# A change to a kernel

A Trainium2 kernel in Tile for eight cores. Each change is traced through the code before it is run; then its result is given, and at the end why.

## The inputs

From the reference program:

~~~python
D_MODEL = 1024
BATCH = 1
SEQ = 512
DEPTH = 1
DA_HEADS = 8
DA_HEAD_DIM = 64
DA_V_DIM = 2 * DA_HEAD_DIM
DA_QK = DA_HEADS * 2 * DA_HEAD_DIM
DA_WIDTH = DA_HEADS * DA_V_DIM
DN_HEADS = 8
DN_KEY_DIM = 128
DN_VAL_DIM = 128
DN_QK = DN_HEADS * DN_KEY_DIM
DN_WIDTH = DN_HEADS * DN_VAL_DIM
DN_CONV = 4
DN_CHUNK = 64
MEM_LEN = 256
CA_HEADS = 4
CA_HEAD_DIM = 256
CA_WIDTH = CA_HEADS * CA_HEAD_DIM
N_BRANCH = 3
BRANCH_WIDTH = 1024
D_FF = 4 * D_MODEL
REL_BUCKETS = 32
REL_MAX_EXACT = 16
REL_MAX_DIST = 128
Q_BLOCK = 128
EPS = 1e-6
IN_SPLITS = (DA_QK, DA_QK, DA_WIDTH,
             DN_QK, DN_QK, DN_WIDTH, DN_WIDTH,
             DN_HEADS, DN_HEADS,
             CA_WIDTH,
             N_BRANCH * D_MODEL)
IN_WIDTH = sum(IN_SPLITS)
SPLIT_IDX = tuple(int(i) for i in np.cumsum(IN_SPLITS)[:-1])
kernel_name = "hybrid_diffattn_gdn_memxattn_gated_merge"
_drawn_inputs = setup_float32
def setup_float32(seed: int = 0) -> dict:
    key = jax.random.key(0)
    ks = jax.random.split(key, 24)
    nrm = jax.random.normal
    f32 = jnp.float32
    return {
        "x": nrm(ks[0], (BATCH, SEQ, D_MODEL), f32),
        "mem": nrm(ks[1], (BATCH, MEM_LEN, D_MODEL), f32),
        "rel_bias": 0.5 * nrm(ks[2], (REL_BUCKETS, DA_HEADS), f32),
        "w_in": nrm(ks[3], (DEPTH, D_MODEL, IN_WIDTH), f32) * D_MODEL ** -0.5,
        "conv_w": nrm(ks[4], (DEPTH, DN_CONV, 2 * DN_QK + DN_WIDTH), f32) * DN_CONV ** -0.5,
        "dn_a_log": jnp.log(jax.random.uniform(ks[5], (DEPTH, DN_HEADS), f32, 1.0, 16.0)),
        "dn_dt_bias": 0.1 * nrm(ks[6], (DEPTH, DN_HEADS), f32),
        "dn_norm_g": 1.0 + 0.1 * nrm(ks[7], (DEPTH, DN_VAL_DIM), f32),
        "da_lambda": 0.1 * nrm(ks[8], (DEPTH, 4, DA_HEAD_DIM), f32),
        "da_subln_g": 1.0 + 0.1 * nrm(ks[9], (DEPTH, DA_V_DIM), f32),
        "mem_norm_g": 1.0 + 0.1 * nrm(ks[10], (DEPTH, D_MODEL), f32),
        "w_mem_kv": nrm(ks[11], (DEPTH, D_MODEL, 2 * CA_WIDTH), f32) * D_MODEL ** -0.5,
        "w_branch": nrm(ks[12], (DEPTH, N_BRANCH, BRANCH_WIDTH, D_MODEL), f32) * BRANCH_WIDTH ** -0.5,
        "w_out": nrm(ks[13], (DEPTH, D_MODEL, D_MODEL), f32) * D_MODEL ** -0.5,
        "ln_mix_pre": 1.0 + 0.1 * nrm(ks[14], (DEPTH, D_MODEL), f32),
        "ln_mix_post": 1.0 + 0.1 * nrm(ks[15], (DEPTH, D_MODEL), f32),
        "ln_ff_pre": 1.0 + 0.1 * nrm(ks[16], (DEPTH, D_MODEL), f32),
        "ln_ff_post": 1.0 + 0.1 * nrm(ks[17], (DEPTH, D_MODEL), f32),
        "w_ff1": nrm(ks[18], (DEPTH, D_MODEL, D_FF), f32) * D_MODEL ** -0.5,
        "w_ff2": nrm(ks[19], (DEPTH, D_FF, D_MODEL), f32) * D_FF ** -0.5,
    }
def setup_float32(seed=0):
    import zlib
    import numpy as np
    out = dict(_drawn_inputs(seed))
    spreads = {}
    factors = {'dn_dt_bias': 36.675,
     'mem_norm_g': 4.746,
     'dn_a_log': 3.177,
     'dn_norm_g': 4.55,
     'da_subln_g': 2.768}
    for name, (base, spread) in spreads.items():
        noise = np.random.default_rng([zlib.crc32(name.encode()), seed]).standard_normal(out[name].shape)
        drawn = base * np.exp(spread * noise) if base else spread * noise
        out[name] = __import__('jax').numpy.asarray(drawn.astype(out[name].dtype))
    for name, factor in factors.items():
        out[name] = (out[name] * factor).astype(out[name].dtype)
    return out
def setup_inputs():
    return {k: jnp.asarray(v).astype(jnp.bfloat16) for k, v in setup_float32(0).items()}
~~~

## The kernel

This version passes the check below. Parts that the changes do not touch are left out, as marked.

~~~python
import math
from contextlib import ExitStack
import numpy as np
import ml_dtypes
import concourse.bass as bass
from concourse import mybir
F32 = mybir.dt.float32
BF = mybir.dt.bfloat16
AF = mybir.ActivationFunctionType
OP = mybir.AluOpType
AX = mybir.AxisListType
ALL8 = ("core_a", "core_b", "hbm")
GROUP = [list(range(8))]
EPS = 1e-6
START_WARM = 40
WARM = 52
NEG = -1e30
SYNC = mybir.DependencyInfo(mybir.DependencyClass.Sync, mybir.DependencyReason.DATA)
LEVELS = (1, 2, 4, 8, 16, 32, 64)
def input_shard_spec():
    return {
        "rel_bias": (None, ALL8),
        "dn_a_log": (None, ALL8),
        "dn_dt_bias": (None, ALL8),
        "w_ff1": (None, None, ALL8),
    }
def _bucket_of(dist):
    d = np.maximum(dist, 1).astype(np.float32)
    large = 16 + (np.log(d / np.float32(16)) / np.float32(np.log(8.0)) * np.float32(16)).astype(np.int32)
    large = np.minimum(large, 31)
    return np.where(dist < 16, dist, large)
def _consts():
    bf = ml_dtypes.bfloat16
    ident = np.eye(128, dtype=np.float32)
# ... lines 35 to 55 left out
def kernel(tc, ins, outs):
    nc = tc.nc
    V, S, G, PE, SP = nc.vector, nc.scalar, nc.gpsimd, nc.tensor, nc.sync
# ... lines 59 to 65 left out
    with ExitStack() as ctx:
        wp = ctx.enter_context(tc.tile_pool(name="wp", bufs=1))
        tp = ctx.enter_context(tc.tile_pool(name="tp", bufs=2))
        PSUM = bass.MemoryType.PSUM
        ps = ctx.enter_context(tc.tile_pool(name="ps", bufs=1, space=PSUM))
        p1 = ExitStack()
        sb = p1.enter_context(tc.tile_pool(name="sb", bufs=1))
        def W(shape, name, dt=BF, tag=None):
            return wp.tile(shape, dt, name=name, tag=tag or name)
        def B(shape, name, dt=BF):
            return sb.tile(shape, dt, name=name, tag=name)
        cnt = [0]
        def T(shape, name, dt=F32, bufs=2):
            cnt[0] += 1
            return tp.tile(shape, dt, name=f"{name}_{cnt[0]}", tag=name, bufs=bufs)
        NB = {"pd": 3, "pa": 2, "pw": 1, "pc": 1, "pg": 1}
        def P(shape, dt=F32, tag="pd"):
            cnt[0] += 1
            return ps.tile(shape, dt, name=f"{tag}_{cnt[0]}", tag=tag, bufs=NB[tag])
        ident = W([128, 128], "ident")
        S.dma_start(out=ident[:], in_=ident_d[:, :])
        rows_a = W([8, 128], "rows_a")
        S.dma_start(out=rows_a[:, :], in_=ins["ln_mix_pre"][0].rearrange("(k p) -> k p", p=128))
# ... lines 89 to 92 left out
        w_in = ins["w_in"][0].rearrange("(k p) n -> p k n", p=128)
        def load_cols(name, off, tag, n=128, mult=128):
            t = W([128, 8, n], name, tag=tag)
            SP.dma_start(out=t[:], in_=w_in[:, :, bass.ds(pid * mult + off, n)])
            return t
# ... lines 98 to 108 left out
        G.dma_start(out=oh[:], in_=oh_d[:, :])
        rel33 = W([33, 1], "rel33")
        V.memset(rel33[32:33, :], 1.0)
        G.dma_start(out=rel33[0:32, :], in_=ins["rel_bias"][:, :])
        G.dma_start(out=rows[0:8, :], in_=ins["mem_norm_g"][0].rearrange("(k p) -> k p", p=128))
        G.dma_start(out=rows[8:16, :], in_=ins["ln_ff_pre"][0].rearrange("(k p) -> k p", p=128))
        G.dma_start(out=rows[16:17, :], in_=ins["da_subln_g"][:, :])
        G.dma_start(out=rows[17:18, :], in_=ins["dn_norm_g"][:, :])
        G.dma_start(out=rows[30:38, :], in_=ins["ln_mix_post"][0].rearrange("(k p) -> k p", p=128))
        G.dma_start(out=rows[38:46, :], in_=ins["ln_ff_post"][0].rearrange("(k p) -> k p", p=128))
        alog = B([128, 1], "alog")
        G.dma_start(out=alog[:], in_=ins["dn_a_log"][0].partition_broadcast(128))
        dtb = B([128, 1], "dtb")
        G.dma_start(out=dtb[:], in_=ins["dn_dt_bias"][0].partition_broadcast(128))
        upper = B([128, 128], "upper", F32)
        G.dma_start(out=upper[:], in_=upper_d[:, :])
        pack = W([128, 10 * 128], "pack")
        G.dma_start(out=pack[:], in_=pack_d[:, :])
        lamv = W([128, 256], "lamv")
        G.dma_start(out=lamv[:], in_=ins["da_lambda"][0].flatten().partition_broadcast(128))
# ... lines 129 to 144 left out
        wbr = ins["w_branch"][0].rearrange("i (k p) n -> i p k n", p=128)
        w_br = [None, None, None]
        ts = [W([128, 2, 1024], f"w_bra{k}", tag=f"b{k}") for k in range(4)]
        for k in range(4):
# ... lines 149 to 155 left out
        for k in range(8):
            t = W([128, 1024], f"w_brb{k}", tag=f"s{4 + k}")
            SP.dma_start(out=t[:], in_=wbr[1, :, k, :])
            w_br[1].append(t[:])
        w_out = W([128, 8, 1024], "w_out")
        w_ov = ins["w_out"][0].rearrange("(k p) n -> p k n", p=128)
# ... lines 162 to 167 left out
        S.preload_act_table_set("natural_log_exp_and_others")
        def warm(after, n):
            with tc.issue_after(after.ins):
                for _ in range(n):
                    PE.matmul(warm_ps[0][:, 0:128], lhsT=onesb[:], rhs=onesb[:], start=True, stop=True)
        mhalf = W([128, 8], "mhalf", F32)
        V.memset(mhalf[:], -0.5)
        epsb = W([128, 3], "epsb", F32)
        V.memset(epsb[:, 2:3], math.log(EPS))
        V.memset(epsb[:, 0:1], EPS)
        V.memset(epsb[:, 1:2], 4 * EPS)
        ones32 = B([128, 128], "ones32", F32)
        V.memset(ones32[:], 1.0)
        onesb = W([128, 128], "onesb")
        V.memset(onesb[:], 1.0)
        warm_ps = [P([128, 512], tag="pc")]
        for _ in range(START_WARM):
            PE.matmul(warm_ps[0][:, 0:128], lhsT=onesb[:], rhs=onesb[:], start=True, stop=True)
        def rsqrt(out, in_, scale, eps, n, tag="rsq_d"):
            t = T([128, 8], tag)
            V.tensor_scalar(out=t[:, 0:n], in0=in_, scalar1=float(scale), scalar2=float(eps), op0=OP.mult, op1=OP.add)
            return G.tensor_tensor(out=out, in0=t[:, 0:n], in1=mhalf[:, 0:n], op=OP.pow)
        def rsqrt_act(out, in_, scale, bias):
            S.activation(out=out, in_=in_, func=AF.Ln, scale=float(scale), bias=bias)
            return S.activation(out=out, in_=out, func=AF.Exp, scale=-0.5)
        pca_ps = P([128, 8], BF, tag="pa")
        PE.transpose(pca_ps[:, :], rows_a[:, :], ident[0:8, 0:8])
        pca = W([128, 8], "pca", F32)
        V.tensor_copy(out=pca[:], in_=pca_ps[:, :])
        ssx = W([128, 4], "ssx", F32)
        rx = W([128, 4], "rx", F32)
        xn = x_sb
        xT = [W([128, 512], f"xT{k}") for k in range(8)]
        trs = [P([128, 2, 512], BF, tag="pd" if k < 3 else "pg") for k in range(4)]
        for t in range(4):
            junk = T([128, 1024], "junk", BF)
            if t % 2 == 0:
                S.activation(out=junk[:], in_=x_sb[t][:], func=AF.Square, accum_out=ssx[:, t:t + 1])
            else:
                V.scalar_tensor_tensor(out=junk[:], in0=x_sb[t][:], scalar=1.0, in1=x_sb[t][:], op0=OP.mult,
                                       op1=OP.mult, accum_out=ssx[:, t:t + 1])
            rsqrt_act(rx[:, t:t + 1], ssx[:, t:t + 1], 1.0 / 1024, epsb[:, 0:1])
            V.tensor_scalar(out=xn[t][:], in0=x_sb[t][:], scalar1=rx[:, t:t + 1], scalar2=None, op0=OP.mult)
            for k in range(8):
                PE.transpose(trs[k // 2][:, k % 2, t * 128:(t + 1) * 128], xn[t][:, k * 128:(k + 1) * 128], ident[:])
        urow = W([1, 640], "urow")
        pr = P([128, 512], tag="pw")
        PE.matmul(pr[0:1, :], lhsT=rel33[:], rhs=oh[:, 0:512], start=True, stop=True)
        S.activation(out=urow[:, 0:512], in_=pr[0:1, :], func=AF.Copy)
        pr = P([128, 128], tag="pa")
        PE.matmul(pr[0:1, :], lhsT=rel33[:], rhs=oh[:, 512:640], start=True, stop=True)
        S.activation(out=urow[:, 512:640], in_=pr[0:1, :], func=AF.Copy)
        R = W([128, 512], "R")
        ua = urow[:]
        toep = bass.AP(tensor=ua.tensor, offset=ua.offset, ap=[[ua.ap[0][0], 1], [1, 128], [1, 512]])
        G.dma_start(out=R[:], in_=toep)
        for k in range(8):
            if k % 2 == 0:
                vx = V.tensor_scalar(out=xT[k][:], in0=trs[k // 2][:, 0, :], scalar1=pca[:, k:k + 1], scalar2=None,
                                     op0=OP.mult)
            else:
                sx = S.activation(out=xT[k][:], in_=trs[k // 2][:, 1, :], func=AF.Copy, scale=pca[:, k:k + 1])
        def proj(w, lo=0, tag="pg", inst=False):
            p = P([128, 512], tag=tag)
            for k in range(8):
                i = PE.matmul(p[:], lhsT=w[:, k, lo:lo + 128], rhs=xT[k][:], start=k == 0, stop=k == 7)
            return (p, i) if inst else p
        late_start = ExitStack()
        late_start.enter_context(tc.issue_after(vx.ins))
        late_start.enter_context(tc.issue_after(sx.ins))
        pcb_ps = P([128, 64], BF, tag="pa")
        PE.transpose(pcb_ps[:, 0:46], rows[:, :], ident[0:46, 0:46])
        pcb = W([128, 46], "pcb", F32)
        V.tensor_copy(out=pcb[:], in_=pcb_ps[:, 0:46])
        V.tensor_copy(out=wtm[:, :, 256:257], in_=wba[:, :, bass.ds(pidv, 1)])
        V.tensor_copy(out=wtm[:, :, 257:258], in_=wba[:, :, bass.ds(pidv + 8, 1)])
# ... lines 244 to 254 left out
        S.activation(out=xc[0][:, 3:515], in_=p[:], func=AF.Copy)
# ... lines 256 to 265 left out
        V.tensor_scalar(out=ba[:, 1, :], in0=ba[:, 1, :], scalar1=dtb[:, 0:1], scalar2=None, op0=OP.add)
        absba = B([128, 8], "absba", F32)
        baf = ba[:].rearrange("p a b -> p (a b)")
        V.scalar_tensor_tensor(out=absba[:], in0=baf, scalar=-1.0, in1=baf, op0=OP.mult, op1=OP.max)
        ealog = B([128, 1], "ealog", F32)
        S.activation(out=ealog[:], in_=alog[:], func=AF.Exp)
        eba = B([128, 8], "eba", F32)
        S.activation(out=eba[:], in_=absba[:], func=AF.Exp, scale=-1.0)
        lnba = B([128, 8], "lnba", F32)
        lni = S.activation(out=lnba[:], in_=eba[:], func=AF.Ln, bias=1.0)
        with tc.issue_after(lni.ins):
            S.preload_act_table_set("exp_and_others")
        lnb = B([128, 4], "lnb", F32)
        V.scalar_tensor_tensor(out=lnb[:], in0=ba[:, 0, :], scalar=0.0, in1=lnba[:, 0:4], op0=OP.min, op1=OP.subtract)
        g = B([128, 4], "g", F32)
        V.scalar_tensor_tensor(out=g[:], in0=ba[:, 1, :], scalar=0.0, in1=lnba[:, 4:8], op0=OP.max, op1=OP.add)
        V.tensor_scalar(out=g[:], in0=g[:], scalar1=ealog[:, 0:1], scalar2=-1.0, op0=OP.mult, op1=OP.mult)
        late_start.close()
        p, pqi = proj(w_q, tag="pd", inst=True)
        vz = S.activation(out=xc[1][:, 3:515], in_=p[:], func=AF.Copy)
        gp = P([128, 16])
        PE.matmul(gp[:, 0:4], lhsT=upper[:], rhs=g[:], start=True, stop=True)
        PE.matmul(gp[:, 4:8], lhsT=ones32[:], rhs=g[:], start=True, stop=True)
        gcl = B([128, 8], "gcl", F32)
        V.tensor_copy(out=gcl[:], in_=gp[:, 0:8])
        gcol, glast = gcl[:, 0:4], gcl[:, 4:8]
        sc_in = B([128, 16], "sc_in", F32)
        V.tensor_copy(out=sc_in[:, 0:8], in_=gcl[:])
        V.tensor_tensor(out=sc_in[:, 8:12], in0=glast, in1=gcol, op=OP.subtract)
        V.tensor_tensor(out=sc_in[:, 12:16], in0=gcol, in1=lnb[:], op=OP.add)
        sce = B([128, 20], "sce", F32)
        S.activation(out=sce[:, 0:16], in_=sc_in[:], func=AF.Exp)
        S.activation(out=sce[:, 16:20], in_=lnb[:], func=AF.Exp)
        e_g, e_last, e_tail, e_bg, beta = (sce[:, 4 * i:4 * i + 4] for i in range(5))
        ngcol = B([128, 4], "ngcol", F32)
        V.tensor_scalar(out=ngcol[:], in0=gcol, scalar1=-1.0, scalar2=None, op0=OP.mult)
        gbc = B([128, 4, 128], "gbc", F32)
        G.tensor_copy(out=gbc[:], in_=g[:].unsqueeze(2).to_broadcast([128, 4, 128]))
# ... lines 304 to 307 left out
        gl = B([128, 4, 128], "gl", F32)
        V.tensor_tensor(out=gl[:], in0=gr[:], in1=mask_l.unsqueeze(1).to_broadcast([128, 4, 128]), op=OP.add)
        V.tensor_tensor(out=ga[:], in0=gr[:], in1=mask_a.unsqueeze(1).to_broadcast([128, 4, 128]), op=OP.add)
        e1, e3 = ga, gl
        def bc(a):
            return a.unsqueeze(2).to_broadcast([128, 4, 128])
        hi = []
        def conv(s):
            p = P([128, 4, 128])
            for t in range(4):
                for j in range(4):
                    PE.matmul(p[:, t, :], lhsT=xc[s][:, t * 128 + j:t * 128 + j + 128], rhs=dg[s][:, j, :],
                              start=j == 0, stop=j == 3)
            th = T([128, 4, 128], "th")
            S.activation(out=th[:], in_=p[:], func=AF.Tanh, scale=0.5)
            h = B([128, 4, 128], f"h{s}")
            hi.append(V.scalar_tensor_tensor(out=h[:], in0=th[:], scalar=1.0, in1=p[:], op0=OP.add, op1=OP.mult))
            return h
        rqk = B([128, 2, 4], "rqk", F32)
        ssqk = B([128, 2, 4], "ssqk", F32)
        def l2hat(h, i):
            sqt = T([128, 4, 128], "sqt", bufs=1)
            if i == 0:
                V.tensor_tensor(out=sqt[:], in0=h[:], in1=h[:], op=OP.mult)
                V.tensor_reduce(out=ssqk[:, i, :], in_=sqt[:], axis=AX.X, op=OP.add)
            else:
                for c in range(4):
                    S.activation(out=sqt[:, c, :], in_=h[:, c, :], func=AF.Square, accum_out=ssqk[:, i, c:c + 1])
            pw = rsqrt(rqk[:, i, :], ssqk[:, i, :], 1.0 if i == 0 else 128.0, 4 * EPS if i == 0 else 512 * EPS, 4)
            return pw
        def hat(h, i):
            ht = B([128, 4, 128], f"hat{i}")
            V.tensor_tensor(out=ht[:], in0=h[:], in1=bc(rqk[:, i, :]), op=OP.mult)
            return ht
        def tr4(src, name, eng):
            p = P([128, 4, 128], BF)
            for c in range(4):
                PE.transpose(p[:, c, :], src[:, c, :], ident[:])
            o = B([128, 4, 128], name)
            if eng == 0:
                V.tensor_copy(out=o[:], in_=p[:])
            else:
                S.activation(out=o[:], in_=p[:], func=AF.Copy)
            return o
        hk = conv(0)
        for c in range(4):
            S.activation(out=e3[:, c, :], in_=gl[:, c, :], func=AF.Exp, scale=-1.0, bias=sc_in[:, 12 + c:13 + c])
        l2hat(hk, 0)
        khat = hat(hk, 0)
        p = proj(w_v, tag="pg")
        S.activation(out=xc[2][:, 3:515], in_=p[:], func=AF.Copy)
        hq = conv(1)
        pw = l2hat(hq, 1)
        ssm = W([128, 2], "ssm", F32)
        rm = W([128, 2], "rm", F32)
        mn = mem_sb
        for t in range(2):
            junk = T([128, 1024], "junk", BF)
            S.activation(out=junk[:], in_=mem_sb[t][:], func=AF.Square, accum_out=ssm[:, t:t + 1])
        rsqrt(rm[:], ssm[:], 1.0 / 1024, EPS, 2, "rsq_m")
        kT = tr4(khat, "kT", 0)
        p = P([128, 4, 128])
# ... lines 370 to 372 left out
        V.scalar_tensor_tensor(out=negL[:], in0=p[:], scalar=-1.0, in1=e3[:], op0=OP.mult, op1=OP.mult)
        xi = []
        XX = [B([128, 2, 2, 128], f"XX{h}") for h in range(2)]
        def x_init():
            idb = ident[:].unsqueeze(1).to_broadcast([128, 2, 128])
            for hh in range(2):
                p = P([128, 2, 128])
                for c in range(2):
                    PE.matmul(p[:, c, :], lhsT=nls[0][:, hh * 2 + c, :], rhs=ident[:], start=True, stop=True)
                V.tensor_tensor(out=XX[hh][:, 0], in0=p[:], in1=idb, op=OP.add)
                xi.append(V.tensor_tensor(out=XX[hh][:, 1], in0=nls[0][:, hh * 2:hh * 2 + 2, :], in1=idb, op=OP.add))
        nls = []
        for li in range(len(LEVELS)):
            t = B([128, 4, 128], f"nl{li}")
            with tc.issue_after(pw.ins):
                nli = (V if li < 3 else G).tensor_tensor(out=t[:], in0=negL[:],
                                                         in1=lvm[li].unsqueeze(1).to_broadcast([128, 4, 128]), op=OP.mult)
            if li == 1:
                x_init()
            nls.append(t)
        def part(ap, s, odd):
            return ap.rearrange("p c (b two s) -> p (c b) two s", two=2, s=s)[:, :, odd, :]
        def level(li):
            s = LEVELS[li]
            nb = 64 // s
# ... lines 398 to 422 left out
        V.tensor_scalar(out=nbg[:], in0=e_bg, scalar1=-1.0, scalar2=None, op0=OP.mult)
        hb = B([128, 4], "hb", F32)
        V.tensor_scalar(out=hb[:], in0=beta, scalar1=0.5, scalar2=None, op0=OP.mult)
# ... lines 426 to 431 left out
        G.tensor_tensor(out=qd[:], in0=qhat[:], in1=bc(e_g), op=OP.mult)
        vk = B([128, 4, 256], "vk")
        with tc.issue_after(nli.ins):
            G.tensor_tensor(out=vk[:, :, 128:256], in0=khat[:], in1=bc(nbg[:]), op=OP.mult)
            G.tensor_tensor(out=vk[:, :, 0:128], in0=hv[:], in1=bc(hb[:]), op=OP.mult)
        kt = B([128, 4, 128], "kt")
        with tc.issue_after(nli.ins):
            G.tensor_tensor(out=kt[:], in0=khat[:], in1=bc(e_tail), op=OP.mult)
        qT = tr4(qhat, "qT", 1)
# ... lines 441 to 444 left out
        V.tensor_tensor(out=aT[:], in0=p[:], in1=e1[:], op=OP.mult)
# ... lines 446 to 448 left out
        thz = T([128, 4, 128], "th")
        S.activation(out=thz[:], in_=zf[:], func=AF.Tanh, scale=0.5)
        sz = B([128, 4, 128], "sz", F32)
        G.tensor_tensor(out=thz[:], in0=thz[:], in1=zf[:], op=OP.mult)
        G.tensor_tensor(out=sz[:], in0=thz[:], in1=zf[:], op=OP.add)
        level(6)
        last_act = []
        gth = [W([128, 512], f"gth{i}") for i in range(3)]
        def gate(i, tag):
            p = proj(w_g[i], tag=tag)
            last_act.append(S.activation(out=gth[i][:], in_=p[:], func=AF.Tanh, scale=0.5))
        uw = B([128, 4, 256], "uw")
        for hh in range(2):
# ... lines 462 to 464 left out
            if hh == 0:
                V.tensor_copy(out=uw[:, 0:2, :], in_=p[:])
            else:
                S.activation(out=uw[:, 2:4, :], in_=p[:], func=AF.Copy)
        sbf = [B([128, 128], f"sbf{c}") for c in range(3)]
        sf = B([128, 128], "sf", F32)
        sp0 = P([128, 128])
        PE.matmul(sp0[:], lhsT=kt[:, 0, :], rhs=uw[:, 0, 0:128], start=True, stop=True)
        V.tensor_copy(out=sbf[0][:], in_=sp0[:])
        V.tensor_copy(out=sf[:], in_=sp0[:])
# ... lines 475 to 477 left out
        amT = B([128, 2, 128], "amT")
        S.activation(out=amT[:], in_=am[:], func=AF.Copy)
        for c in (1, 2):
            p = P([128, 128])
            PE.matmul(p[:], lhsT=kt[:, c, :], rhs=uw[:, c, 0:128], start=True, stop=False)
            PE.matmul(p[:], lhsT=amT[:, c - 1, :], rhs=sbf[c - 1][:], start=False, stop=True)
            V.scalar_tensor_tensor(out=sbf[c][:], in0=sf[:], scalar=e_last[:, c:c + 1], in1=p[:], op0=OP.mult, op1=OP.add)
            if c < 2:
                V.scalar_tensor_tensor(out=sf[:], in0=sf[:], scalar=e_last[:, c:c + 1], in1=p[:], op0=OP.mult, op1=OP.add)
        gate(0, "pg")
        qe = P([128, 3, 128])
        for c in (1, 2, 3):
            PE.matmul(qe[:, c - 1, :], lhsT=uw[:, c, 128:256], rhs=aT[:, c, :], start=True, stop=True)
        qeT = B([128, 3, 128], "qeT")
        V.tensor_tensor(out=qeT[:], in0=qe[:], in1=qdT[:, 1:4, :], op=OP.add)
        ybT = W([128, 512], "ybT")
        sso = W([128, 4], "sso", F32)
        ro = B([128, 4], "ro", F32)
        gdn = B([128, 1], "gdn", F32)
        V.tensor_scalar(out=gdn[:], in0=pcb[:, 17:18], scalar1=0.5, scalar2=None, op0=OP.mult)
        po = P([128, 4, 128])
        for c in range(4):
            PE.matmul(po[:, c, :], lhsT=aT[:, c, :], rhs=uw[:, c, 0:128], start=True, stop=c == 0)
            if c > 0:
                PE.matmul(po[:, c, :], lhsT=qeT[:, c - 1, :], rhs=sbf[c - 1][:], start=False, stop=True)
        for c in range(4):
            jk = T([128, 128], "jk", BF)
            S.activation(out=jk[:], in_=po[:, c, :], func=AF.Square, accum_out=sso[:, c:c + 1])
        oz32 = T([128, 4, 128], "sqt", bufs=1)
        V.tensor_tensor(out=oz32[:], in0=po[:], in1=sz[:], op=OP.mult)
        rsqrt(ro[:], sso[:], 1.0 / 128, EPS, 4)
        oz = sb.tile([128, 4, 128], BF, name="oz", tag="hat1")
        V.tensor_tensor(out=oz[:], in0=oz32[:], in1=bc(ro[:]), op=OP.mult)
        gate(1, "pd")
        pt = P([128, 4, 128], BF)
        for c in range(4):
            PE.transpose(pt[:, c, :], oz[:, c, :], ident[:])
        S.activation(out=ybT[:], in_=pt[:].rearrange("p a b -> p (a b)"), func=AF.Copy, scale=gdn[:, 0:1])
        p1.close()
        late = ctx.enter_context(tc.tile_pool(name="late", bufs=1, reuse_waits="tile"))
        late_tiles = [late.tile([128, 2, 1024], BF, name=f"w2e{i}", tag=f"w2e{i}") for i in range(8)]
        ordered = tc.issue_after(hi[1].ins)
        ordered.__enter__()
        lam_t = T([128, 128], "lam_t", bufs=1)
        lam_s = W([128, 2], "lam_s", F32)
        V.tensor_tensor(out=lam_t[:].rearrange("p (a b) -> p a b", a=2),
                        in0=lamv[:].rearrange("p (a c b) -> p a c b", a=2, c=2)[:, :, 0, :],
                        in1=lamv[:].rearrange("p (a c b) -> p a c b", a=2, c=2)[:, :, 1, :], op=OP.mult)
        V.tensor_reduce(out=lam_s[:], in_=lam_t[:].rearrange("p (a b) -> p a b", a=2), axis=AX.X, op=OP.add)
        lam_e = W([128, 2], "lam_e", F32)
        S.activation(out=lam_e[:], in_=lam_s[:], func=AF.Exp)
        lam_neg = W([128, 1], "lam_neg", F32)
        V.scalar_tensor_tensor(out=lam_neg[:], in0=lam_e[:, 1:2], scalar=-0.2, in1=lam_e[:, 0:1], op0=OP.add,
                               op1=OP.subtract)
        ordered.__exit__(None, None, None)
        qz = W([128, 2, 512], "qz")
        V.memset(qz[:], 0.0)
        p = proj(w_daq, tag="pa")
        S.activation(out=qz[0:64, 0, :], in_=p[0:64, :], func=AF.Copy)
        S.activation(out=qz[64:128, 1, :], in_=p[64:128, :], func=AF.Copy)
        kda = W([128, 512], "kda")
        p = proj(w_dak, tag="pa")
        S.activation(out=kda[:], in_=p[:], func=AF.Copy)
        yaT = W([128, 512], "yaT")
        gsub = W([128, 1], "gsub", F32)
        V.tensor_scalar(out=gsub[:], in0=pcb[:, 16:17], scalar1=0.8, scalar2=None, op0=OP.mult)
        ssa = W([128, 4], "ssa", F32)
        ra = W([128, 4], "ra", F32)
        for qb in (3, 2, 1, 0):
            kc = (qb + 1) * 128
            pps, sms = [], []
            for m in range(2):
                sp_ = P([128, 512], tag="pa")
                PE.matmul(sp_[:, 0:kc], lhsT=qz[:, m, qb * 128:(qb + 1) * 128], rhs=kda[:, 0:kc], start=True, stop=False)
                lo = max(kc - 256, 0)
                PE.matmul(sp_[:, lo:kc], lhsT=anti, rhs=R[:, 512 - kc + lo:512], start=False, stop=True)
                mx = T([128, 1], f"mx{m}")
                V.tensor_reduce(out=mx[:], in_=sp_[:, 0:kc], axis=AX.X, op=OP.max)
                V.tensor_scalar(out=mx[:], in0=mx[:], scalar1=-0.125, scalar2=None, op0=OP.mult)
                pp = T([128, 512], f"pp{m}", BF)
                sm = T([128, 1], f"sm{m}")
                last_act.append(S.activation(out=pp[:, 0:kc], in_=sp_[:, 0:kc], func=AF.Exp, scale=0.125, bias=mx[:],
                                             accum_out=sm[:]))
                pps.append(pp)
                sms.append(sm)
            c1 = T([128, 1], "c1")
            V.reciprocal(out=c1[:], in_=sms[1][:])
            V.scalar_tensor_tensor(out=c1[:], in0=c1[:], scalar=lam_neg[:, 0:1], in1=sms[0][:], op0=OP.mult, op1=OP.mult)
            z2 = T([128, 1], "z2")
            V.scalar_tensor_tensor(out=z2[:], in0=sms[0][:], scalar=EPS, in1=sms[0][:], op0=OP.mult, op1=OP.mult)
            ww = T([128, 512], "ww", BF)
            V.scalar_tensor_tensor(out=ww[:, 0:kc], in0=pps[1][:, 0:kc], scalar=c1[:], in1=pps[0][:, 0:kc], op0=OP.mult,
                                   op1=OP.add)
            work = P([128, 512], tag="pw")
            pt = work[:, 0:256].bitcast(BF)
            for kb in range(qb + 1):
                PE.transpose(pt[:, kb * 128:(kb + 1) * 128], ww[:, kb * 128:(kb + 1) * 128], ident[:])
            wTd = T([128, 512], "wTd", BF)
            V.tensor_copy(out=wTd[:, 0:kc], in_=pt[:, 0:kc])
            po = work[:, 256:384]
            for kb in range(qb + 1):
                PE.matmul(po, lhsT=wTd[:, kb * 128:(kb + 1) * 128], rhs=vda[:, kb, :], start=kb == 0, stop=kb == qb)
            jk = T([128, 128], "jka", BF)
            S.activation(out=jk[:], in_=po, func=AF.Square, accum_out=ssa[:, qb:qb + 1])
            V.scalar_tensor_tensor(out=z2[:], in0=ssa[:, qb:qb + 1], scalar=1.0 / 128, in1=z2[:], op0=OP.mult, op1=OP.add)
            G.tensor_tensor(out=ra[:, qb:qb + 1], in0=z2[:], in1=mhalf[:, 0:1], op=OP.pow)
            on = T([128, 128], "on", BF)
            V.tensor_scalar(out=on[:], in0=po, scalar1=ra[:, qb:qb + 1], scalar2=None, op0=OP.mult)
            pt = work[:, 384:448].bitcast(BF)
            PE.transpose(pt, on[:], ident[:])
            yai = S.activation(out=yaT[:, qb * 128:(qb + 1) * 128], in_=pt, func=AF.Copy, scale=gsub[:, 0:1])
        for t in range(2):
            V.tensor_scalar(out=mn[t][:], in0=mem_sb[t][:], scalar1=rm[:, t:t + 1], scalar2=None, op0=OP.mult)
        mT = W([128, 8, 256], "mT", tag="q3")
        for kk in range(2):
            tr = P([128, 4, 256], BF, tag="pc")
            for j in range(4):
                for t in range(2):
                    k = kk * 4 + j
                    PE.transpose(tr[:, j, t * 128:(t + 1) * 128], mn[t][:, k * 128:(k + 1) * 128], ident[:])
            for j in range(4):
                k = kk * 4 + j
                S.activation(out=mT[:, k, :], in_=tr[:, j, :], func=AF.Copy, scale=pcb[:, k:k + 1])
        mkT = W([128, 2, 256], "mkT")
        p = P([128, 2, 256], tag="pc")
        for j in range(2):
            for k in range(8):
                PE.matmul(p[:, j, :], lhsT=w_mk[:, k, j * 128:(j + 1) * 128], rhs=mT[:, k, :], start=k == 0, stop=k == 7)
        S.activation(out=mkT[:], in_=p[:], func=AF.Copy)
        mv = W([128, 2, 128], "mv")
        p = P([128, 2, 128], tag="pc")
        for j in range(2):
            for k in range(8):
                PE.matmul(p[:, j, :], lhsT=mT[:, k, j * 128:(j + 1) * 128], rhs=w_mv[:, k, :], start=k == 0, stop=k == 7)
        S.activation(out=mv[:], in_=p[:], func=AF.Copy)
        cqT = [W([128, 512], f"cqT{j}") for j in range(2)]
        for j in range(2):
            p = proj(w_cq, j * 128)
            S.activation(out=cqT[j][:], in_=p[:], func=AF.Copy)
        pn = W([128, 4, 256], "pn")
        for tt in range(2):
            p = P([128, 2, 256], tag="pc" if tt == 0 else "pd")
            for j in range(2):
                t = tt * 2 + j
                for kd in range(2):
                    PE.matmul(p[:, j, :], lhsT=cqT[kd][:, t * 128:(t + 1) * 128], rhs=mkT[:, kd, :], start=kd == 0,
                              stop=kd == 1)
            mx = T([128, 2], "mxc")
            V.tensor_reduce(out=mx[:], in_=p[:], axis=AX.X, op=OP.max)
            V.tensor_scalar(out=mx[:], in0=mx[:], scalar1=-0.0625, scalar2=None, op0=OP.mult)
            sm = T([128, 2], "smc")
            pc = T([128, 2, 256], "pc", BF, bufs=1)
            for j in range(2):
                last_act.append(S.activation(out=pc[:, j, :], in_=p[:, j, :], func=AF.Exp, scale=0.0625,
                                             bias=mx[:, j:j + 1], accum_out=sm[:, j:j + 1]))
            V.reciprocal(out=sm[:], in_=sm[:])
            for j in range(2):
                V.tensor_scalar(out=pn[:, tt * 2 + j, :], in0=pc[:, j, :], scalar1=sm[:, j:j + 1], scalar2=None, op0=OP.mult)
        gate(2, "pg")
        pt = P([128, 2, 512], BF, tag="pc")
        for mb in range(2):
            for t in range(4):
                PE.transpose(pt[:, mb, t * 128:(t + 1) * 128], pn[:, t, mb * 128:(mb + 1) * 128], ident[:])
        pcT = W([128, 2, 512], "pcT")
        V.tensor_copy(out=pcT[:, 0], in_=pt[:, 0])
        S.activation(out=pcT[:, 1], in_=pt[:, 1], func=AF.Copy)
        p = P([128, 512], tag="pc")
        for mb in range(2):
            PE.matmul(p[:], lhsT=mv[:, mb, :], rhs=pcT[:, mb, :], start=mb == 0, stop=mb == 1)
        ycT = W([128, 512], "ycT")
        yci = S.activation(out=ycT[:], in_=p[:], func=AF.Copy)
        w1 = [W([128, 512], f"w1_{k}", tag=f"xT{k}") for k in range(8)]
        w2 = [late_tiles[0:4], late_tiles[4:8], [W([128, 2, 1024], f"w2b{k}", tag=f"b{k}") for k in range(4)],
              [W([128, 2, 1024], f"w2q{k}", tag=f"q{k}") for k in range(4)]]
        w2v = ins["w_ff2"][0].rearrange("(r m p) n -> m p r n", p=128, m=4)
        w1v = ins["w_ff1"][0].rearrange("(k p) n -> k p n", p=128)
        paced = []
        def load_w2(i, after=None, js=range(4)):
            for j in js:
                d = SP.dma_start(out=w2[i][j][:], in_=w2v[i, :, 2 * j:2 * j + 2, :])
                first = paced[-2] if len(paced) > 1 else None
                for one in (first, after):
                    if one is not None:
                        tc.add_manual_dep(d.ins, one.ins.name, SYNC, reason="pace of the weight loads")
                paced.append(d)
        load_w2(0)
        load_w2(1, js=(0,))
        grv = [W([128, 8, 64], f"grv{i}") for i in range(3)]
        yrv = [W([128, 8, 64], f"yrv{i}") for i in range(3)]
        mix = W([128, 8, 64], "mix", tag="gth0")
        def exchange(pairs, stream=None):
            with tc.collective(replica_groups=GROUP, shared_outs=[dst[:] for _, dst in pairs], sems=len(pairs),
                               stream=stream) as cc:
                for i, (src, dst) in enumerate(pairs):
                    cc.remote_dma_broadcast_einops(dst[:], src[:].rearrange("p (s f) -> p s f", s=8),
                                                   remote_sem=cc.sems[i], rearrange="R p S f -> S p R f")
                for i, (src, dst) in enumerate(pairs):
                    cc.wait_inc(cc.sems[i], 16, acquire=[dst[:]])
        acc = [None]
        def branch(i):
            p = P([128, 8, 64], tag="pd")
            for oc in range(8):
                for k in range(8):
                    mi = PE.matmul(p[:, oc, :], lhsT=w_br[i][k][:, oc * 128:(oc + 1) * 128], rhs=yrv[i][:, k, :],
                                   start=k == 0, stop=k == 7)
                    if i == 2 and oc == 0 and k == 0:
                        load_w2(1, mi, (1, 2, 3))
                        for kk in range(8):
                            d = SP.dma_start(out=w1[kk][:], in_=w1v[kk])
                            tc.add_manual_dep(d.ins, mi.ins.name, SYNC, reason="weights after the exchange")
            t = W([128, 8, 64], f"mixt{i}", F32, tag=("pn", "xr", "pcT")[i])
            mxi = V.scalar_tensor_tensor(out=t[:], in0=grv[i][:], scalar=1.0, in1=p[:], op0=OP.add, op1=OP.mult)
            if acc[0] is None:
                acc[0] = t
            elif i == 2:
                V.tensor_tensor(out=acc[0][:], in0=acc[0][:], in1=t[:], op=OP.add)
            else:
                V.tensor_tensor(out=mix[:], in0=acc[0][:], in1=t[:], op=OP.add)
            return mxi
        exchange([(gth[0], grv[0]), (ybT, yrv[1]), (gth[1], grv[1]), (gth[2], grv[2])])
        branch(1)
        exchange([(yaT, yrv[0]), (ycT, yrv[2])], "y")
        branch(2)
        mxi = branch(0)
        with ExitStack() as after:
            for one in last_act + [yci, yai]:
                after.enter_context(tc.issue_after(one.ins))
            S.preload_act_table_set("natural_log_exp_and_others")
            xresT = W([128, 8, 64], "xresT")
            xg2 = W([128, 8, 64], "xg2", F32, tag="pack")
            g12 = W([128, 8], "g12", F32)
            G.tensor_tensor(out=g12[:], in0=pcb[:, 30:38], in1=pcb[:, 8:16], op=OP.mult)
            pt = P([128, 8, 64], BF, tag="pg")
            for k in range(8):
                PE.transpose(pt[:, k, :], xr[:, k * 128:(k + 1) * 128], ident[0:64, 0:64])
            S.activation(out=xresT[:], in_=pt[:], func=AF.Copy)
            G.tensor_tensor(out=xg2[:], in0=xresT[:], in1=pcb[:, 8:16].unsqueeze(2).to_broadcast([128, 8, 64]), op=OP.mult)
        load_w2(3, mxi, (0, 1))
        def bk(a):
            return a.unsqueeze(1).to_broadcast([128, 8, 64])
        def gk(lo):
            return pcb[:, lo:lo + 8].unsqueeze(2).to_broadcast([128, 8, 64])
        def tok_ssq(src):
            sq = T([128, 8, 64], "sq", BF)
            pp_ = P([128, 64], tag="pw")
            for h in range(2):
                S.activation(out=sq[:, 4 * h:4 * h + 4], in_=src[:, 4 * h:4 * h + 4], func=AF.Square)
                for k in range(4 * h, 4 * h + 4):
                    i = PE.matmul(pp_[:], lhsT=onesb[:], rhs=sq[:, k, :], start=k == 0, stop=k == 7)
            return pp_, i
        po = P([128, 8, 64], tag="pc")
        for oc in range(8):
# ... lines 730 to 735 left out
        V.tensor_tensor(out=og[:], in0=po[:], in1=g12[:].unsqueeze(2).to_broadcast([128, 8, 64]), op=OP.mult)
        n2 = [W([128, 4, 64], f"n2_{h}") for h in range(2)]
        for h in range(2):
            sl = slice(4 * h, 4 * h + 4)
            V.tensor_tensor(out=og[:, sl], in0=og[:, sl], in1=r1[:].unsqueeze(1).to_broadcast([128, 4, 64]), op=OP.mult)
            n2i = V.tensor_tensor(out=n2[h][:], in0=og[:, sl], in1=xg2[:, sl], op=OP.add)
        n2r = [W([128, 8, 256], f"n2r{h}", tag=f"c{h}") for h in range(2)]
        hid = [W([128, 512], f"hid{m}", tag=("kda", "mkT", "R", "vda")[m]) for m in range(4)]
        hidr = [W([128, 8, 64], f"hidr{m}", tag=("cqT0", "cqT1", "hr2", "hr3")[m]) for m in range(4)]
        with tc.collective(replica_groups=GROUP, shared_outs=[t[:] for t in n2r], sems=2) as cc:
            for h in range(2):
                cc.remote_dma_broadcast_einops(n2r[h][:], n2[h][:].rearrange("p k t -> p (k t)"), remote_sem=cc.sems[h],
# ... lines 748 to 751 left out
        warm(si, WARM)
        pm = [P([128, 512], tag="pd" if m < 3 else "pg") for m in range(4)]
        for h in range(2):
            for m in range(4):
# ... lines 756 to 769 left out
        V.tensor_tensor(out=hg[:], in0=hg[:], in1=bk(r1[:]), op=OP.mult)
        V.tensor_tensor(out=hres[:], in0=hg[:], in1=xresT[:], op=OP.add)
        pp_, _ = tok_ssq(hres)
        e2 = W([128, 64], "e2", F32)
        S.activation(out=e2[:], in_=pp_[:], func=AF.Ln, scale=1.0 / 1024, bias=epsb[:, 0:1])
        S.activation(out=e2[:], in_=e2[:], func=AF.Exp, scale=2.0, bias=epsb[:, 2:3])
# ... lines 776 to 789 left out
        V.scalar_tensor_tensor(out=r3[:], in0=pp_[:], scalar=1.0 / 1024, in1=e2[:], op0=OP.mult, op1=OP.add)
        S.activation(out=r3[:], in_=r3[:], func=AF.Ln)
        S.activation(out=r3[:], in_=r3[:], func=AF.Exp, scale=-0.5)
        fg = T([128, 8, 64], "th")
        V.tensor_tensor(out=fg[:], in0=pf[:], in1=gk(38), op=OP.mult)
# ... lines 795 to 815 left out
        S.dma_start(out=ov[1], in_=finr[1][:])
~~~

## The check

Each version is built for the chip and then run in the instruction-level simulator with its race detector on. The run must end, and the outputs must be finite and agree with the reference within bounds. A version can fail by a data race, a semaphore race, a deadlock, NaN or inf, wrong values, a read of memory that it has not written, or a refusal by the build. The simulator fills memory that was never written with NaN and refuses most reads of bytes that still belong to an earlier tile. Tile gives a tile its slot at its first write; tiles of one tag take their slots in the order in which the code first writes them, while other ready work may be reordered; a deadlock over slots is found when the kernel is built.

## Change 1, to the kernel above

~~~diff
--- before.py
+++ after.py
@@ -187,6 +187,8 @@
             t = T([128, 8], tag)
             V.tensor_scalar(out=t[:, 0:n], in0=in_, scalar1=float(scale), scalar2=float(eps), op0=OP.mult, op1=OP.add)
             return G.tensor_tensor(out=out, in0=t[:, 0:n], in1=mhalf[:, 0:n], op=OP.pow)
+        def rsqrt_sum(out, in_, eps):
+            return G.scalar_tensor_tensor(out=out, in0=in_, scalar=eps, in1=mhalf[:, 0:in_.shape[-1]], op0=OP.add, op1=OP.pow)
         def rsqrt_act(out, in_, scale, bias):
             S.activation(out=out, in_=in_, func=AF.Ln, scale=float(scale), bias=bias)
             return S.activation(out=out, in_=out, func=AF.Exp, scale=-0.5)
@@ -333,7 +335,10 @@
             else:
                 for c in range(4):
                     S.activation(out=sqt[:, c, :], in_=h[:, c, :], func=AF.Square, accum_out=ssqk[:, i, c:c + 1])
-            pw = rsqrt(rqk[:, i, :], ssqk[:, i, :], 1.0 if i == 0 else 128.0, 4 * EPS if i == 0 else 512 * EPS, 4)
+            if i == 0:
+                pw = rsqrt_sum(rqk[:, i, :], ssqk[:, i, :], 4 * EPS)
+            else:
+                pw = rsqrt(rqk[:, i, :], ssqk[:, i, :], 128.0, 512 * EPS, 4)
             return pw
         def hat(h, i):
             ht = B([128, 4, 128], f"hat{i}")
@@ -484,7 +489,6 @@
             V.scalar_tensor_tensor(out=sbf[c][:], in0=sf[:], scalar=e_last[:, c:c + 1], in1=p[:], op0=OP.mult, op1=OP.add)
             if c < 2:
                 V.scalar_tensor_tensor(out=sf[:], in0=sf[:], scalar=e_last[:, c:c + 1], in1=p[:], op0=OP.mult, op1=OP.add)
-        gate(0, "pg")
         qe = P([128, 3, 128])
         for c in (1, 2, 3):
             PE.matmul(qe[:, c - 1, :], lhsT=uw[:, c, 128:256], rhs=aT[:, c, :], start=True, stop=True)
@@ -494,7 +498,7 @@
         sso = W([128, 4], "sso", F32)
         ro = B([128, 4], "ro", F32)
         gdn = B([128, 1], "gdn", F32)
-        V.tensor_scalar(out=gdn[:], in0=pcb[:, 17:18], scalar1=0.5, scalar2=None, op0=OP.mult)
+        V.tensor_scalar(out=gdn[:], in0=pcb[:, 17:18], scalar1=0.5 * math.sqrt(128), scalar2=None, op0=OP.mult)
         po = P([128, 4, 128])
         for c in range(4):
             PE.matmul(po[:, c, :], lhsT=aT[:, c, :], rhs=uw[:, c, 0:128], start=True, stop=c == 0)
@@ -505,10 +509,10 @@
             S.activation(out=jk[:], in_=po[:, c, :], func=AF.Square, accum_out=sso[:, c:c + 1])
         oz32 = T([128, 4, 128], "sqt", bufs=1)
         V.tensor_tensor(out=oz32[:], in0=po[:], in1=sz[:], op=OP.mult)
-        rsqrt(ro[:], sso[:], 1.0 / 128, EPS, 4)
+        rsqrt_sum(ro[:], sso[:], 128 * EPS)
         oz = sb.tile([128, 4, 128], BF, name="oz", tag="hat1")
         V.tensor_tensor(out=oz[:], in0=oz32[:], in1=bc(ro[:]), op=OP.mult)
-        gate(1, "pd")
+        gate(0, "pd")
         pt = P([128, 4, 128], BF)
         for c in range(4):
             PE.transpose(pt[:, c, :], oz[:, c, :], ident[:])
@@ -540,10 +544,11 @@
         S.activation(out=kda[:], in_=p[:], func=AF.Copy)
         yaT = W([128, 512], "yaT")
         gsub = W([128, 1], "gsub", F32)
-        V.tensor_scalar(out=gsub[:], in0=pcb[:, 16:17], scalar1=0.8, scalar2=None, op0=OP.mult)
+        V.tensor_scalar(out=gsub[:], in0=pcb[:, 16:17], scalar1=0.8 * math.sqrt(128), scalar2=None, op0=OP.mult)
         ssa = W([128, 4], "ssa", F32)
         ra = W([128, 4], "ra", F32)
-        for qb in (3, 2, 1, 0):
+        yai = []
+        def da_block(qb):
             kc = (qb + 1) * 128
             pps, sms = [], []
             for m in range(2):
@@ -564,7 +569,7 @@
             V.reciprocal(out=c1[:], in_=sms[1][:])
             V.scalar_tensor_tensor(out=c1[:], in0=c1[:], scalar=lam_neg[:, 0:1], in1=sms[0][:], op0=OP.mult, op1=OP.mult)
             z2 = T([128, 1], "z2")
-            V.scalar_tensor_tensor(out=z2[:], in0=sms[0][:], scalar=EPS, in1=sms[0][:], op0=OP.mult, op1=OP.mult)
+            V.scalar_tensor_tensor(out=z2[:], in0=sms[0][:], scalar=128 * EPS, in1=sms[0][:], op0=OP.mult, op1=OP.mult)
             ww = T([128, 512], "ww", BF)
             V.scalar_tensor_tensor(out=ww[:, 0:kc], in0=pps[1][:, 0:kc], scalar=c1[:], in1=pps[0][:, 0:kc], op0=OP.mult,
                                    op1=OP.add)
@@ -579,13 +584,12 @@
                 PE.matmul(po, lhsT=wTd[:, kb * 128:(kb + 1) * 128], rhs=vda[:, kb, :], start=kb == 0, stop=kb == qb)
             jk = T([128, 128], "jka", BF)
             S.activation(out=jk[:], in_=po, func=AF.Square, accum_out=ssa[:, qb:qb + 1])
-            V.scalar_tensor_tensor(out=z2[:], in0=ssa[:, qb:qb + 1], scalar=1.0 / 128, in1=z2[:], op0=OP.mult, op1=OP.add)
-            G.tensor_tensor(out=ra[:, qb:qb + 1], in0=z2[:], in1=mhalf[:, 0:1], op=OP.pow)
+            rsqrt_sum(ra[:, qb:qb + 1], ssa[:, qb:qb + 1], z2[:, 0:1])
             on = T([128, 128], "on", BF)
             V.tensor_scalar(out=on[:], in0=po, scalar1=ra[:, qb:qb + 1], scalar2=None, op0=OP.mult)
             pt = work[:, 384:448].bitcast(BF)
             PE.transpose(pt, on[:], ident[:])
-            yai = S.activation(out=yaT[:, qb * 128:(qb + 1) * 128], in_=pt, func=AF.Copy, scale=gsub[:, 0:1])
+            yai.append(S.activation(out=yaT[:, qb * 128:(qb + 1) * 128], in_=pt, func=AF.Copy, scale=gsub[:, 0:1]))
         for t in range(2):
             V.tensor_scalar(out=mn[t][:], in0=mem_sb[t][:], scalar1=rm[:, t:t + 1], scalar2=None, op0=OP.mult)
         mT = W([128, 8, 256], "mT", tag="q3")
@@ -598,6 +602,7 @@
             for j in range(4):
                 k = kk * 4 + j
                 S.activation(out=mT[:, k, :], in_=tr[:, j, :], func=AF.Copy, scale=pcb[:, k:k + 1])
+        da_block(3)
         mkT = W([128, 2, 256], "mkT")
         p = P([128, 2, 256], tag="pc")
         for j in range(2):
@@ -610,12 +615,13 @@
             for k in range(8):
                 PE.matmul(p[:, j, :], lhsT=mT[:, k, j * 128:(j + 1) * 128], rhs=w_mv[:, k, :], start=k == 0, stop=k == 7)
         S.activation(out=mv[:], in_=p[:], func=AF.Copy)
+        da_block(2)
         cqT = [W([128, 512], f"cqT{j}") for j in range(2)]
         for j in range(2):
             p = proj(w_cq, j * 128)
             S.activation(out=cqT[j][:], in_=p[:], func=AF.Copy)
         pn = W([128, 4, 256], "pn")
-        for tt in range(2):
+        def ca_scores(tt):
             p = P([128, 2, 256], tag="pc" if tt == 0 else "pd")
             for j in range(2):
                 t = tt * 2 + j
@@ -633,7 +639,10 @@
             V.reciprocal(out=sm[:], in_=sm[:])
             for j in range(2):
                 V.tensor_scalar(out=pn[:, tt * 2 + j, :], in0=pc[:, j, :], scalar1=sm[:, j:j + 1], scalar2=None, op0=OP.mult)
-        gate(2, "pg")
+        ca_scores(0)
+        da_block(1)
+        ca_scores(1)
+        da_block(0)
         pt = P([128, 2, 512], BF, tag="pc")
         for mb in range(2):
             for t in range(4):
@@ -646,6 +655,7 @@
             PE.matmul(p[:], lhsT=mv[:, mb, :], rhs=pcT[:, mb, :], start=mb == 0, stop=mb == 1)
         ycT = W([128, 512], "ycT")
         yci = S.activation(out=ycT[:], in_=p[:], func=AF.Copy)
+        gate(1, "pg")
         w1 = [W([128, 512], f"w1_{k}", tag=f"xT{k}") for k in range(8)]
         w2 = [late_tiles[0:4], late_tiles[4:8], [W([128, 2, 1024], f"w2b{k}", tag=f"b{k}") for k in range(4)],
               [W([128, 2, 1024], f"w2q{k}", tag=f"q{k}") for k in range(4)]]
@@ -694,13 +704,15 @@
             else:
                 V.tensor_tensor(out=mix[:], in0=acc[0][:], in1=t[:], op=OP.add)
             return mxi
-        exchange([(gth[0], grv[0]), (ybT, yrv[1]), (gth[1], grv[1]), (gth[2], grv[2])])
-        branch(1)
-        exchange([(yaT, yrv[0]), (ycT, yrv[2])], "y")
+        exchange([(ybT, yrv[1]), (gth[0], grv[0])])
+        with tc.issue_after(yai[-1].ins):
+            branch(1)
+        gate(2, "pg")
+        exchange([(gth[1], grv[1]), (yaT, yrv[0]), (ycT, yrv[2]), (gth[2], grv[2])], "y")
         branch(2)
         mxi = branch(0)
         with ExitStack() as after:
-            for one in last_act + [yci, yai]:
+            for one in last_act + [yci] + yai:
                 after.enter_context(tc.issue_after(one.ins))
             S.preload_act_table_set("natural_log_exp_and_others")
             xresT = W([128, 8, 64], "xresT")
~~~

### Trace

1. The diff, in order.
 - `rsqrt_sum` is new: one GpSimd `scalar_tensor_tensor`, add then pow, on `in_`, `eps` and `mhalf`.
 - `l2hat(…, 0)` uses it on `ssqk[:, 0, :]`, writing `rqk[:, 0, :]`. Case 1 keeps `rsqrt`.
 - `gate(0, "pg")` before `qe` is removed.
 - `gdn` gains a factor sqrt(128). `ro` comes from `rsqrt_sum(…, 128 * EPS)`. `gate(1, "pd")` becomes `gate(0, "pd")`.
 - `gsub` gains sqrt(128), `z2` gains 128, and `ra` comes from `rsqrt_sum` with `z2[:, 0:1]` as scalar. `yai` becomes a list.
 - The `qb` loop becomes `da_block(qb)`, called for 3, 2, 1, 0 among the cross-attention stages. The `tt` loop becomes `ca_scores(tt)`.
 - `gate(2, "pg")` before the `pt` transposes is removed; `gate(1, "pg")` follows `ycT`.
 - The first exchange carries `ybT` and `gth[0]`. `branch(1)` follows under `issue_after`, then `gate(2, "pg")`, then an exchange of `gth[1]`, `yaT`, `ycT`, `gth[2]`.
 - The preload's list takes `yai` as a list.

2. `rsqrt_sum` operands. For `ssqk[:, 0, :]` the last dimension is 4, so `in1` is `mhalf[:, 0:4]`; the same holds for `sso`. For `ssa[:, qb:qb + 1]` it is 1. `mhalf` is [128, 8] and filled with -0.5 early. All operands are in SBUF, so the rule that GpSimd cannot touch PSUM is respected. Whether the builder takes `scalar_tensor_tensor` with pow on that engine is not something the Trainium skill says; the engine already does pow through `tensor_tensor`. This leaves a small residue of doubt.

3. Is the arithmetic preserved? For `i == 0` the old scale was 1.0 and the offset 4·EPS, identical. For `ro`, (s/128 + EPS)^-0.5 equals sqrt(128)·(s + 128·EPS)^-0.5, and `gdn` holds 0.5·sqrt(128), applied as the `scale` of the `ybT` copy. For `ra`, the old `z2` was EPS·sm² and the sum was ssa/128 + z2; the new sum is ssa + 128·EPS·sm², with `gsub` at 0.8·sqrt(128). The bf16 tiles `oz` and `on` are smaller, by about 11.3, which costs no relative precision. The values agree.

4. Do the moved attention blocks deadlock on PSUM tags? `da_block` uses "pa" (2 slots) for `sp_` and "pw" (1 slot) for `work`. Between the blocks the code uses "pc", "pg" and, for `tt == 1`, "pd". In "pc" the order is `tr`, `tr`, `mkT`'s p, `mv`'s p, `ca_scores(0)`'s p, then `pt` and `ycT`'s p; each is fully read by lines before the next is written. A `work` tile ends with its own `yai` copy before the next block. No tile of one tag is needed after a later tile of that tag begins.

5. Names inside the functions. `da_block(3)` reads `qz`, `kda`, `R`, `vda`, `lam_neg`, `gsub`, `ssa` and `ra`. Of these, all but `vda`, whose writer is not printed, are written or created above the first call. `ca_scores(0)` comes after both `cqT` copies and `mkT`. The `pt` transposes read `pn[:, 0:4]` after both `ca_scores` calls. `mT` needs `mn`, which still comes first. Each of these has its writer.

6. Do moved gates read `xT` after its slots are taken? `w1` reuses tags `xT0`…`xT7`, and its DMAs are issued inside `branch(2)` at `i == 2 and oc == 0 and k == 0`. `gate(1)` and `gate(2)` are both written before `branch(2)`, so those reads are traced first and the DMAs wait for them. Tag "pg" has one slot: `proj(w_cq, 0)`, `proj(w_cq, 128)`, gate 1, gate 2, then the `xr` transposes, each drained by a ScalarE instruction. The tags of `w_g` are in left-out lines; not guessed at. `mix` takes `gth0`, written in `branch(0)`, after the first exchange read `gth[0]`.

7. The `issue_after(yai[-1].ins)` block adds edges only from instructions on ScalarE. For `i = 1`, `branch` traces TensorE matmuls and VectorE instructions, with no loads. The block adds nothing and cannot form a cycle. The preload list still holds all three gates, because `last_act` is filled before it is read.

8. Semaphores of the exchanges. `sems=len(pairs)` gives 2 and then 4, one per pair, each waited at 16 with `acquire=[dst[:]]`. The counts fit the lists.

9. Which received buffers does each branch read, and who has written them by then? `branch(i)` reads `rhs=yrv[i][:, k, :]` and `in0=grv[i][:]`.
 - Before: the first exchange filled `grv[0]`, `yrv[1]`, `grv[1]`, `grv[2]`; `branch(1)` then read `yrv[1]` and `grv[1]`.
 - After: `exchange([(ybT, yrv[1]), (gth[0], grv[0])])` fills `yrv[1]` and `grv[0]` only.
 - `branch(1)`, first trip: matmul with `yrv[1][:, 0, :]`, written. Middle and last trips, through oc = 7 and k = 7: the same buffer. Then `mxi = V.scalar_tensor_tensor(out=t[:], in0=grv[i][:], …)` reads `grv[1]`.
 - The only writer of `grv[1]` is `(gth[1], grv[1])` in the second exchange, which is written after `branch(1)`.

10. Could anything close this? Dependencies follow the order in which the code writes accesses, so the read cannot be made to wait for a later write; the later write would instead wait for the read. `grv` tiles are made by `W([128, 8, 64], f"grv{i}")` with their own tags, so no earlier tile under that name supplies the bytes, and no memset precedes. `branch` is wholly printed and not changed by the diff. The swap of gates 0 and 1 moved gate 0 forward, yet the branch run first is 1, so the gate sent early is the one it does not use. The suspicion stands: `grv[1]` is read before its first write.

11. The remaining consumers. `branch(2)` reads `yrv[2]` and `grv[2]`, both in the second exchange. `branch(0)` reads `yrv[0]` from the second exchange and `grv[0]` from the first. Both are sound.

12. Weighing. The read of `grv[1]` in `branch(1)` is certain on every schedule and every core. It is a read of a tile that nothing has written. Its nature is a read of unwritten memory. The GpSimd operand form is a lesser doubt. The forecast is failure by an unwritten read.

Verdict before the run: it reads memory that it has not written, or goes out of bounds (chance of passing: 3 in 100).

### Result

The version was refused by the build.

~~~text
ValueError: I-520: Engine Pool is invalid for TensorScalarPtr instruction. Must be DVE. A scalar_tensor_tensor runs only on the Vector engine (DVE), and the compiler refuses the program. Use nc.vector.scalar_tensor_tensor
~~~

## Trying a fix

The message says that a scalar_tensor_tensor issued on Pool becomes a TensorScalarPtr instruction, which only the Vector engine may run. The change's only such line is the return of `rsqrt_sum`, used for `rqk`, `ro` and `ra`. The repair must keep add then power and take `eps` as a number or as `z2[:, 0:1]`. The add goes to `V.tensor_scalar` and the power to the kernel's `G.tensor_tensor` form, in place in `out`, with no new tile. The build stopped before a second fault: steps 9 and 10 hold, `branch(1)` reads `grv[1]`, which only the later exchange fills. Exchanging gates 0 and 1 where they are computed and sent supplies it, and still leaves the first exchange waiting for only one early gate.

~~~diff
--- before.py
+++ after.py
@@ -189,5 +189,6 @@
             return G.tensor_tensor(out=out, in0=t[:, 0:n], in1=mhalf[:, 0:n], op=OP.pow)
         def rsqrt_sum(out, in_, eps):
-            return G.scalar_tensor_tensor(out=out, in0=in_, scalar=eps, in1=mhalf[:, 0:in_.shape[-1]], op0=OP.add, op1=OP.pow)
+            V.tensor_scalar(out=out, in0=in_, scalar1=eps, scalar2=None, op0=OP.add)
+            return G.tensor_tensor(out=out, in0=out, in1=mhalf[:, 0:in_.shape[-1]], op=OP.pow)
         def rsqrt_act(out, in_, scale, bias):
             S.activation(out=out, in_=in_, func=AF.Ln, scale=float(scale), bias=bias)
@@ -513,5 +514,5 @@
         oz = sb.tile([128, 4, 128], BF, name="oz", tag="hat1")
         V.tensor_tensor(out=oz[:], in0=oz32[:], in1=bc(ro[:]), op=OP.mult)
-        gate(0, "pd")
+        gate(1, "pd")
         pt = P([128, 4, 128], BF)
         for c in range(4):
@@ -656,5 +657,5 @@
         ycT = W([128, 512], "ycT")
         yci = S.activation(out=ycT[:], in_=p[:], func=AF.Copy)
-        gate(1, "pg")
+        gate(0, "pg")
         w1 = [W([128, 512], f"w1_{k}", tag=f"xT{k}") for k in range(8)]
         w2 = [late_tiles[0:4], late_tiles[4:8], [W([128, 2, 1024], f"w2b{k}", tag=f"b{k}") for k in range(4)],
@@ -705,9 +706,9 @@
                 V.tensor_tensor(out=mix[:], in0=acc[0][:], in1=t[:], op=OP.add)
             return mxi
-        exchange([(ybT, yrv[1]), (gth[0], grv[0])])
+        exchange([(ybT, yrv[1]), (gth[1], grv[1])])
         with tc.issue_after(yai[-1].ins):
             branch(1)
         gate(2, "pg")
-        exchange([(gth[1], grv[1]), (yaT, yrv[0]), (ycT, yrv[2]), (gth[2], grv[2])], "y")
+        exchange([(gth[0], grv[0]), (yaT, yrv[0]), (ycT, yrv[2]), (gth[2], grv[2])], "y")
         branch(2)
         mxi = branch(0)
~~~

Both instruction forms already build in this kernel, and the in-place power takes no space. `branch(1)` now finds both buffers filled, and the pair counts stay 2 and 4. `mix` takes the slot of `gth0` only in `branch(0)`, after the exchange that sends it. The new risk is `w_g[0]`, read later than before: its tag is in left-out lines and could be reused by `mT`. Chance of passing: 80 in 100.

The patched version passed the check.

The run confirms that the build takes the split form, and the check reports no other fault; the patched version was not run on a chip. The patch cures the fault for the check and gives up sending gate 0 in the first exchange: gate 1 takes its place. No run tested the version without the gate and exchange hunks, so that they are needed rests on the printed code alone. Swapping only the two pairs is another place to mend, but the first exchange would then wait for a gate computed after `ycT`.

## Why change 1 failed

The rule is the build's own: a `scalar_tensor_tensor` belongs to the Vector engine, whatever ALU operations it names. Before the change, `rsqrt` and the `ra` lines kept the fused arithmetic on `V` and gave `G` only the power, as a `tensor_tensor`.

The second fault has its own rule: dependencies follow the written order, so a read written before the tile's first write has nothing to wait for. No run showed its message.

On a chip. The build refuses this version, so no program exists and nothing reaches a chip.

The trace in hindsight. Step 2 went wrong. It reached the deciding line, checked memory and shapes, and left the engine's right to the instruction as "a small residue of doubt", because the engine "already does pow through `tensor_tensor`". That assumed that a legal ALU operation makes a different instruction legal. In the kernel before the change every printed `scalar_tensor_tensor` is on `V`; on `G` the printed compute calls are only `tensor_tensor` and `tensor_copy`. That pattern was a warning; the rule itself is printed only in the message.

Step 12 then ranked the unwritten read above a possible refusal of the operand form, though a refusal by the build is met before any run.

Steps 9 and 10 found a second fault in the code; the patched version fills `grv[1]` before `branch(1)`, so it does not have it. One remark in step 10 is false: the diff does not move gate 0 forward. It moves gate 0 later, from before `qe` to the old place of gate 1, and gate 1 later still, to after `ycT`. The finding about `grv[1]` does not rest on that remark.

Step 7's conclusion holds, though its reason is short: `issue_after` covers the engine of its instruction, and `yai[-1]` is an activation.

To carry over. A `scalar_tensor_tensor` is issued on the Vector engine only. When a change issues an instruction on an engine that does not yet run it in the kernel, check that the engine takes that instruction, not only that it takes the ALU operation in another instruction. A doubt about build legality ranks before any fault that needs a run.
